# Gated short-convolution layer followed by gated causal attention layer with linear bias

A Trainium2 kernel in Tile, and a series of changes to it. Each change is traced through the code, then its result is given.

The kernel streams 80 weight units from HBM through `raws`, and `split` turns each into a high and a low F32R part (`whi`, `wlo`), so that three matmul products replace one fp32 product. `step` splits the next `AHEAD` units, runs the matmuls of its own unit, and then calls the functions that `at` queued for that unit. The first 32 units feed the convolution gates, the next 8 its output projection, and the last 40 the q, k, v, gate and output projections; the attention of the eight head pairs (`att_s`, `att_t`, `att_v`) is placed between them by `slots`. All PSUM results share eight one-bank slots of tag `mm`, and SBUF is divided among the pools `one`, `rawp`, `wp` and `tp`. Dependencies between engines follow from the tiles that each instruction reads and writes, and a tile whose tag is full waits at its first write until an earlier tile of that tag has no reader left.

## The reference

~~~python
import jax, jax.numpy as jnp
from jax import lax
import numpy as np
D_MODEL = 1024
BATCH = 1
SEQ = 256
DEPTH = 2
N_MIXERS = 2
CONV_WIDTH = D_MODEL
CONV_K = 3
N_HEADS = 16
HEAD_DIM = D_MODEL // N_HEADS
ATTN_WIDTH = N_HEADS * HEAD_DIM
MOBA_BLOCK = 256
MOBA_TOPK = 3
Q_CHUNK = 64
N_CONV_LAYERS = (DEPTH + 1) // 2
N_ATTN_LAYERS = DEPTH // 2
EPS = 1e-6
NEG = -1e30
kernel_name = "hybrid_shortconv_moba_gated"
def rms_norm(x, g):
    x32 = x.astype(jnp.float32)
    y = x32 * lax.rsqrt(jnp.mean(x32 * x32, axis=-1, keepdims=True) + EPS)
    return (y * g.astype(jnp.float32)).astype(x.dtype)
def alibi_slopes(n_heads):
    return jnp.asarray(2.0 ** (-8.0 * np.arange(1, n_heads + 1) / n_heads), dtype=jnp.float32)
def short_conv_mixer(h, w_in, conv_w, w_out):
    S = h.shape[1]
    b_gate, c_gate, xv, z = jnp.split(h @ w_in, 4, axis=-1)
    u = c_gate * xv
    u_pad = jnp.pad(u, ((0, 0), (CONV_K - 1, 0), (0, 0)))
    conv = conv_w[0] * u_pad[:, 0:S]
    for k in range(1, CONV_K):
        conv = conv + conv_w[k] * u_pad[:, k:k + S]
    y = b_gate * conv * jax.nn.silu(z)
    return y @ w_out
def moba_mixer(h, w_in, q_gain, k_gain, w_out):
    Bsz, S, _ = h.shape
    q, k, v, z = jnp.split(h @ w_in, 4, axis=-1)
    def heads(t):
        return t.reshape(Bsz, S, N_HEADS, HEAD_DIM).transpose(0, 2, 1, 3)
    q = rms_norm(heads(q), q_gain) * (HEAD_DIM ** -0.5)
    k = rms_norm(heads(k), k_gain)
    v = heads(v)
    n_blk = -(-S // MOBA_BLOCK)
    s_pad = n_blk * MOBA_BLOCK
    pad = ((0, 0), (0, 0), (0, s_pad - S), (0, 0))
    q, k, v = jnp.pad(q, pad), jnp.pad(k, pad), jnp.pad(v, pad)
    k_blocks = k.reshape(Bsz, N_HEADS, n_blk, MOBA_BLOCK, HEAD_DIM)
    v_blocks = v.reshape(Bsz, N_HEADS, n_blk, MOBA_BLOCK, HEAD_DIM)
    k_mean = jnp.mean(k_blocks.astype(jnp.float32), axis=3).astype(k.dtype)
    topk = min(MOBA_TOPK, n_blk)
    slopes = alibi_slopes(N_HEADS)
    n_chunk = s_pad // Q_CHUNK
    h_ar = jnp.arange(N_HEADS)[:, None, None]
    blk_ar = jnp.arange(n_blk)
    key_off = jnp.arange(MOBA_BLOCK)
    q_off = jnp.arange(Q_CHUNK)
    def chunk(i):
        b = i // n_chunk
        c = i % n_chunk
        t0 = c * Q_CHUNK
        qc = lax.dynamic_slice_in_dim(q[b], t0, Q_CHUNK, axis=1)
        kb = k_blocks[b]
        vb = v_blocks[b]
        q_blk = t0 // MOBA_BLOCK
        t_pos = t0 + q_off
        gate = jnp.einsum('hqd,hnd->hqn', qc, k_mean[b]).astype(jnp.float32)
        gate = jnp.where(blk_ar < q_blk, gate, NEG)
        _, idx = lax.top_k(gate, topk)
        valid = idx < q_blk
        k_sel = kb[h_ar, idx]
        v_sel = vb[h_ar, idx]
        s_past = jnp.einsum('hqd,hqjkd->hqjk', qc, k_sel).astype(jnp.float32)
        past_dist = (t_pos[None, :, None, None] - (idx[..., None] * MOBA_BLOCK + key_off)).astype(jnp.float32)
        s_past = s_past - slopes[:, None, None, None] * past_dist
        s_past = jnp.where(valid[..., None], s_past, NEG)
        k_own = lax.dynamic_index_in_dim(kb, q_blk, axis=1, keepdims=False)
        v_own = lax.dynamic_index_in_dim(vb, q_blk, axis=1, keepdims=False)
        own_dist = t_pos[:, None] - (q_blk * MOBA_BLOCK + key_off)[None, :]
        s_own = jnp.einsum('hqd,hkd->hqk', qc, k_own).astype(jnp.float32)
        s_own = jnp.where(own_dist[None] >= 0,
                          s_own - slopes[:, None, None] * own_dist.astype(jnp.float32)[None], NEG)
        n_past = topk * MOBA_BLOCK
        scores = jnp.concatenate([s_past.reshape(N_HEADS, Q_CHUNK, n_past), s_own], axis=-1)
        p = jax.nn.softmax(scores, axis=-1).astype(v.dtype)
        p_past = p[..., :n_past].reshape(N_HEADS, Q_CHUNK, topk, MOBA_BLOCK)
        p_own = p[..., n_past:]
        return (jnp.einsum('hqjk,hqjkd->hqd', p_past, v_sel)
                + jnp.einsum('hqk,hkd->hqd', p_own, v_own))
    out = lax.map(chunk, jnp.arange(Bsz * n_chunk))
    out = out.reshape(Bsz, n_chunk, N_HEADS, Q_CHUNK, HEAD_DIM).transpose(0, 1, 3, 2, 4)
    out = out.reshape(Bsz, s_pad, ATTN_WIDTH)[:, :S]
    y = out * jax.nn.silu(z)
    return y @ w_out
def setup_inputs(seed: int = 0) -> dict:
    key = jax.random.key(seed)
    ks = jax.random.split(key, 10)
    f32 = jnp.float32
    x = jax.random.normal(ks[0], (BATCH, SEQ, D_MODEL), f32)
    norm_g = 1.0 + 0.02 * jax.random.normal(ks[1], (DEPTH, D_MODEL), f32)
    conv_w_in = jax.random.normal(ks[2], (N_CONV_LAYERS, D_MODEL, 4 * CONV_WIDTH), f32) * D_MODEL ** -0.5
    conv_w = jax.random.normal(ks[3], (N_CONV_LAYERS, CONV_K, CONV_WIDTH), f32) * CONV_K ** -0.5
    conv_w_out = jax.random.normal(ks[4], (N_CONV_LAYERS, CONV_WIDTH, D_MODEL), f32) * CONV_WIDTH ** -0.5
    attn_w_in = jax.random.normal(ks[5], (N_ATTN_LAYERS, D_MODEL, 4 * ATTN_WIDTH), f32) * D_MODEL ** -0.5
    q_norm_g = 1.0 + 0.02 * jax.random.normal(ks[6], (N_ATTN_LAYERS, HEAD_DIM), f32)
    k_norm_g = 1.0 + 0.02 * jax.random.normal(ks[7], (N_ATTN_LAYERS, HEAD_DIM), f32)
    attn_w_out = jax.random.normal(ks[8], (N_ATTN_LAYERS, ATTN_WIDTH, D_MODEL), f32) * ATTN_WIDTH ** -0.5
    return {"x": x, "norm_g": norm_g, "conv_w_in": conv_w_in, "conv_w": conv_w,
            "conv_w_out": conv_w_out, "attn_w_in": attn_w_in, "q_norm_g": q_norm_g,
            "k_norm_g": k_norm_g, "attn_w_out": attn_w_out}
def reference(x, norm_g, conv_w_in, conv_w, conv_w_out, attn_w_in, q_norm_g, k_norm_g, attn_w_out):
    h = x
    for i in range(DEPTH):
        hn = rms_norm(h, norm_g[i])
        j = i // N_MIXERS
        if i % N_MIXERS == 0:
            h = h + short_conv_mixer(hn, conv_w_in[j], conv_w[j], conv_w_out[j])
        else:
            h = h + moba_mixer(hn, attn_w_in[j], q_norm_g[j], k_norm_g[j], attn_w_out[j])
    return h
_drawn_inputs = setup_inputs
def setup_inputs(seed=0):
    import zlib
    import numpy as np
    out = dict(_drawn_inputs(seed))
    spreads = {}
    factors = {'q_norm_g': 8.0, 'k_norm_g': 8.0}
    for name, (base, spread) in spreads.items():
        noise = np.random.default_rng([zlib.crc32(name.encode()), seed]).standard_normal(out[name].shape)
        drawn = base * np.exp(spread * noise) if base else spread * noise
        out[name] = __import__('jax').numpy.asarray(drawn.astype(out[name].dtype))
    for name, factor in factors.items():
        out[name] = (out[name] * factor).astype(out[name].dtype)
    return out
~~~

## The kernel

This version passes the check below.

~~~python
from contextlib import ExitStack
import concourse.bass as bass
import concourse.tile as tile
from concourse import mybir
from concourse._compat import with_exitstack
from concourse.masks import make_identity
F32 = mybir.dt.float32
F32R = mybir.dt.float32r
AF = mybir.ActivationFunctionType
ALU = mybir.AluOpType
AX = mybir.AxisListType
P = 128
S = 256
DM = 1024
KT = DM // P
NH = 16
HD = 64
NPAIR = NH // 2
EPS = 1e-6
MASKED = -1e30 * 2.0**8
BLOCKS = (
    [("ci", 1024, "K"), ("ci", 2048, "F"), ("ci", 0, "F"), ("ci", 3072, "F")]
    + [("ci", 1536, "F"), ("ci", 2560, "F"), ("ci", 512, "F"), ("ci", 3584, "F")]
    + [("co", 0, "K"), ("co", 512, "F")]
    + [("ai", 1024, "K"), ("ai", 0, "K"), ("ai", 2048, "K")]
    + [("ai", 1536, "K"), ("ai", 512, "K"), ("ai", 2560, "K")]
    + [("ai", 3072, "F"), ("ai", 3584, "F")]
    + [("ao", 0, "K"), ("ao", 512, "F")]
)
NU = 80
AHEAD = 3
WARM = 8
@with_exitstack
def hybrid_kernel(
    ctx: ExitStack,
    tc: tile.TileContext,
    xT: bass.AP,
    w: bass.AP,
    small: bass.AP,
    out: bass.AP,
):
    nc = tc.nc
    pe, dve, act, pool = nc.tensor, nc.vector, nc.scalar, nc.gpsimd
    one = ctx.enter_context(tc.tile_pool(name="one", bufs=1))
    rawp = ctx.enter_context(tc.tile_pool(name="rawp", bufs=4))
    wp = ctx.enter_context(tc.tile_pool(name="wp", bufs=AHEAD + 2))
    tp = ctx.enter_context(tc.tile_pool(name="tp", bufs=2))
    psm = ctx.enter_context(tc.tile_pool(name="psm", bufs=8, space=bass.MemoryType.PSUM))
    def bank_m():
        return psm.tile([P, 512], F32, tag="mm", name="mm")
    def bank_a():
        return bank_m()
    act.preload_act_table(AF.Silu)
    sm = one.tile([P, 42], F32, name="sm")
    x_sb = one.tile([P, KT, S], F32, tag="xsz", name="x_sb")
    ident = one.tile([P, P], F32, name="ident")
    ones = one.tile([P, 2], F32, name="ones")
    nhalf = one.tile([P, 8], F32, name="nhalf")
    dist = one.tile([P, S], F32, name="dist")
    g0, g1, taps = sm[:, 0:8], sm[:, 8:16], sm[:, 16:40]
    zero = one.tile([P, 512], mybir.dt.bfloat16, tag="rb", name="zero")
    dve.memset(zero, 0.0)
    idle = psm.tile([P, 512], F32, tag="mm", name="mm")
    for _ in range(WARM):
        pe.matmul(idle, lhsT=zero[:, 0:P], rhs=zero, start=True, stop=True)
    raws, his, los = {}, {}, {}
    def load(g):
        if 2 * g >= NU or g in raws:
            return
        raws[g] = rawp.tile([P, 2, 1024], F32, name="raw")
        if g < 3:
            return
        nc.sync.dma_start(raws[g], w[2 * g : 2 * g + 2].rearrange("u p e -> p u e"))
    def split(u, parts=1):
        if u >= NU or u in his:
            return
        raw = raws[u // 2][:, u % 2, :]
        his[u] = wp.tile([P, 1024], F32R, name="whi")
        los[u] = wp.tile([P, 1024], F32R, name="wlo")
        n = 1024 // parts
        for i in range(parts):
            c = slice(i * n, (i + 1) * n)
            act.copy(his[u][:, c], raw[:, c])
            dve.tensor_sub(los[u][:, c], raw[:, c], his[u][:, c].bitcast(F32))
        if u % 2 == 1:
            load(u // 2 + 4)
    def three(o, wh, wl, x, start, stop):
        pe.matmul(o, lhsT=wh, rhs=x, start=start, stop=stop, skip_group_check=True)
        pe.matmul(o[:, 0:S], lhsT=wl, rhs=x[:, 0, :], start=False, stop=stop, skip_group_check=True)
    def add_halves(o, ps):
        low = tp.tile([P, S], F32, name="low")
        act.copy(low, ps[:, S:512])
        dve.tensor_add(o, ps[:, 0:S], low)
    load(0)
    w0v = raws[0].rearrange("p u (k f) -> p (u k) f", f=512)
    w0s = w[0:2].rearrange("u p (k f) -> p u k f", f=512)
    nc.sync.dma_start(w0v[:, 0, 0:S], w0s[:, 0, 0, 0:S])
    nc.sync.dma_start(x_sb[:, 0, :], xT[:, 0, :])
    pool.dma_start(sm, small)
    nc.sync.dma_start(w0v[:, 0, S:512], w0s[:, 0, 0, S:512])
    for k in range(1, 4):
        nc.sync.dma_start(x_sb[:, k, :], xT[:, k, :])
        nc.sync.dma_start(w0v[:, k, :], w0s[:, k // 2, k % 2, :])
    load(1)
    for i in range(2):
        nc.sync.dma_start(x_sb[:, 4 + 2 * i : 6 + 2 * i, :], xT[:, 4 + 2 * i : 6 + 2 * i, :])
        nc.sync.dma_start(raws[1][:, i, :], w[2 + i])
    load(2)
    for i in range(2):
        nc.sync.dma_start(raws[2][:, i, :], w[4 + i])
    for g in range(3, 4):
        load(g)
    dve.memset(ones, 1.0)
    dve.memset(nhalf, -0.5)
    xs = one.tile([P, KT, 2, S], F32R, name="xs")
    ys = one.tile([P, KT, 2, S], F32R, name="ys")
    ssum = one.tile([P, S], F32, name="ssum")
    def split_x(k):
        act.activation(xs[:, k, 0], x_sb[:, k], AF.Copy, scale=g0[:, k : k + 1])
        dve.scalar_tensor_tensor(
            xs[:, k, 1], x_sb[:, k], g0[:, k : k + 1], xs[:, k, 0].bitcast(F32), op0=ALU.mult, op1=ALU.subtract
        )
    def sumsq(src, k):
        if k == 0:
            pool.tensor_mul(ssum, src, src)
        else:
            sq = tp.tile([P, S], F32, name="sq", bufs=3)
            if k < 5:
                pool.tensor_mul(sq, src, src)
            else:
                act.activation(sq, src, AF.Square)
            pool.tensor_add(ssum, ssum, sq)
    def norm_stats(name, bank):
        v = one.tile([P, 2], F32, name=f"v{name}")
        r = one.tile([P, 2], F32, name=f"r{name}")
        rb = one.tile([P, S], F32, tag="rb", name=f"rb{name}")
        ps = bank()
        for t in range(2):
            pe.matmul(ps[:, 2 * t : 2 * t + 2], lhsT=ssum[:, t * P : (t + 1) * P], rhs=ones, start=True, stop=True)
        dve.tensor_scalar(v, ps[:, 0:4:2], 1.0 / DM, EPS, op0=ALU.mult, op1=ALU.add)
        pool.tensor_tensor(r, v, nhalf[:, 0:2], op=ALU.pow)
        return v, r, rb
    def norm_bcast(r, rb, bank):
        ps = bank()
        for t in range(2):
            pe.matmul(
                ps[:, t * P : (t + 1) * P], lhsT=r[:, t : t + 1].to_broadcast([P, P]), rhs=ident, start=True, stop=True
            )
        act.copy(rb, ps[:, 0:S])
    NT1 = 4
    c2t = one.tile([P, NT1, S], F32, tag="vh", name="c2")
    cvt = one.tile([P, NT1, S], F32, tag="vl", name="cv")
    c2 = [c2t[:, i] for i in range(NT1)]
    cv = [cvt[:, i] for i in range(NT1)]
    up = [one.tile([P, S + 2], F32, name=f"up_{i}") for i in range(2)]
    for i in range(2):
        dve.memset(up[i][:, 0:2], 0.0)
    st = {}
    def ev_c(j, ps):
        add_halves(c2[j % NT1], ps)
        pool.tensor_mul(c2[j % NT1], c2[j % NT1], st["r2"])
    def ev_x(j, ps):
        u, c = up[j % 2], cv[j % NT1]
        add_halves(u[:, 2 : S + 2], ps)
        pool.tensor_mul(u[:, 2 : S + 2], u[:, 2 : S + 2], c2[j % NT1])
        act.activation(c, u[:, 0:S], AF.Copy, scale=taps[:, j : j + 1])
        for i in (1, 2):
            dve.scalar_tensor_tensor(
                c, u[:, i : i + S], taps[:, 8 * i + j : 8 * i + j + 1], c, op0=ALU.mult, op1=ALU.add
            )
    def ev_b(j, ps):
        b = tp.tile([P, S], F32, tag="z", name="b")
        add_halves(b, ps)
        pool.tensor_mul(cv[j % NT1], b, cv[j % NT1])
    def split_y(j, y):
        act.copy(ys[:, j, 0], y)
        dve.tensor_sub(ys[:, j, 1], y, ys[:, j, 0].bitcast(F32))
    def ev_z(j, ps):
        z = tp.tile([P, S], F32, name="z")
        add_halves(z, ps)
        pool.tensor_mul(z, z, st["rb"])
        s = tp.tile([P, S], F32, name="s")
        act.activation(s, z, AF.Silu)
        pool.tensor_mul(s, s, st["rb"])
        y = tp.tile([P, S], F32, name="y")
        pool.tensor_mul(y, s, cv[j % NT1])
        split_y(j, y)
    def mm_f(u, x, joined=False):
        ps = bank_m()
        wh = his[u].rearrange("p (k f) -> p k f", f=P)
        wl = los[u].rearrange("p (k f) -> p k f", f=P)
        for k in range(KT):
            if not joined:
                three(ps, wh[:, k], wl[:, k], x[:, k], k == 0, k == KT - 1)
                continue
            for i, (a, b) in enumerate(((wh, 0), (wh, 1), (wl, 0))):
                last = k == KT - 1 and i == 2
                pe.matmul(ps[:, 0:S], lhsT=a[:, k], rhs=x[:, k, b], start=(k == 0 and i == 0), stop=last)
        return ps
    def mm_k(u, kp, banks, x, ks=(0, 1)):
        wh = his[u].rearrange("p (k f) -> p k f", f=512)
        wl = los[u].rearrange("p (k f) -> p k f", f=512)
        for kk in ks:
            k = 2 * kp + kk
            for f in range(4):
                c = slice(f * P, (f + 1) * P)
                three(banks[f], wh[:, kk, c], wl[:, kk, c], x[:, k], k == 0, k == KT - 1)
    def mm_t(u, kp, banks, x):
        wh = his[u].rearrange("p (k f) -> p k f", f=512)
        wl = los[u].rearrange("p (k f) -> p k f", f=512)
        for kk in range(2):
            k = 2 * kp + kk
            for t in range(2):
                c = slice(t * P, (t + 1) * P)
                o, a, b = banks[t], x[:, k, 0, c], x[:, k, 1, c]
                pe.matmul(o, lhsT=a, rhs=wh[:, kk], start=(k == 0), stop=False)
                pe.matmul(o, lhsT=a, rhs=wl[:, kk], start=False, stop=False)
                pe.matmul(o, lhsT=b, rhs=wh[:, kk], start=False, stop=(k == KT - 1))
    h1 = one.tile([P, KT, S], F32, name="h1")
    gg = one.tile([P, 1], F32, name="gg")
    epsv = one.tile([P, 2], F32, name="epsv")
    def ev_h1(j, ps):
        dve.tensor_add(h1[:, j], ps[:, 0:S], x_sb[:, j])
        dve.tensor_add(h1[:, j], ps[:, S:512], h1[:, j])
        act.activation(xs[:, j, 0], h1[:, j], AF.Copy, scale=g1[:, j : j + 1])
        dve.scalar_tensor_tensor(
            xs[:, j, 1], h1[:, j], g1[:, j : j + 1], xs[:, j, 0].bitcast(F32), op0=ALU.mult, op1=ALU.subtract
        )
        sumsq(h1[:, j], j)
    def ev_gate(j, ps):
        z = tp.tile([P, S], F32, name="z")
        add_halves(z, ps)
        pool.tensor_mul(z, z, st["rb"])
        s = tp.tile([P, S], F32, name="s")
        act.activation(s, z, AF.Silu)
        y = tp.tile([P, S], F32, name="y")
        dve.tensor_mul(y, s, st["av"][:, j])
        split_y(j, y)
    kn = {}
    def ev_qk(name, t, ps):
        sq = tp.tile([P, 512], F32, name="sqk")
        act.activation(sq, ps, AF.Square)
        ss = tp.tile([P, 8], F32, name="ss")
        dve.tensor_reduce(ss, sq.rearrange("p (h d) -> p h d", d=HD), axis=AX.X, op=ALU.add)
        dve.tensor_scalar(ss, ss, 1.0 / HD, epsv[:, t : t + 1], op0=ALU.mult, op1=ALU.add)
        rk = tp.tile([P, 8], F32, name="rk")
        pool.tensor_tensor(rk, ss, nhalf, op=ALU.pow)
        n = tp.tile([P, 512], F32, name="kn")
        dve.tensor_mul(
            n.rearrange("p (h d) -> p h d", d=HD),
            ps.rearrange("p (h d) -> p h d", d=HD),
            rk[:, :, None].to_broadcast([P, 8, HD]),
        )
        kn[name, t] = n
    def tr_qk(name, half, t):
        n = kn.pop((name, t))
        ps = bank_a()
        for i in range(4):
            pe.transpose(ps[:, i * P : (i + 1) * P], n[:, i * P : (i + 1) * P], ident)
        psv = ps.rearrange("p (j t) -> p j t", t=P)
        ts = slice(t * P, (t + 1) * P)
        if t == 0:
            st[name, half] = one.tile([P, 2, 4, S], F32R, tag=f"{name}T", name=f"{name}T")
            if name == "k":
                st["kl", half] = one.tile([P, 4, S], F32R, tag="kl", name="kl")
        both = st[name, half]
        for s in range(2):
            r, r2 = slice(s * HD, s * HD + HD), slice(HD - s * HD, P - s * HD)
            hi = both[r, s, :, ts]
            if name == "k":
                act.activation(hi, psv[r], AF.Copy, scale=gg[r])
                dve.scalar_tensor_tensor(
                    st["kl", half][r, :, ts], psv[r], gg[r], hi.bitcast(F32), op0=ALU.mult, op1=ALU.subtract
                )
                pool.tensor_copy(both[r2, s, :, ts], hi.bitcast(F32))
            else:
                act.copy(hi, psv[r])
                dve.tensor_sub(both[r2, s, :, ts], psv[r], hi.bitcast(F32))
    def ev_v(half, t, ps):
        if t == 0:
            st["vh", half] = one.tile([P, 2, 512], F32R, tag="vh", name="vh")
            st["vl", half] = one.tile([P, 2, 512], F32R, tag="vl", name="vl")
        vh, vl = st["vh", half], st["vl", half]
        act.activation(vh[:, t], ps, AF.Copy, scale=st["r"][:, t : t + 1])
        dve.scalar_tensor_tensor(
            vl[:, t], ps, st["r"][:, t : t + 1], vh[:, t].bitcast(F32), op0=ALU.mult, op1=ALU.subtract
        )
    biases, probs, pts = {}, {}, {}
    def make_bias(j):
        b = tp.tile([P, 2, S], F32, name="bias", bufs=3)
        for s in range(2):
            slope = 2.0 ** (-8.0 * (2 * j + s + 1) / NH)
            pool.tensor_scalar(b[:, s], dist, slope, 1.0, op0=ALU.mult, op1=ALU.mult)
        biases[j] = b
    def att_s(j):
        sc = [bank_a(), bank_a()]
        half, jj = j // 4, j % 4
        k, q, kl = st["k", half], st["q", half], st["kl", half]
        for q0, k1, c0 in ((0, P, 0), (P, S, P)):
            for s in range(2):
                o = sc[s][:, c0 : c0 + k1]
                pe.matmul(o, lhsT=q[:, s, jj, q0 : q0 + P], rhs=k[:, s, jj, 0:k1], start=True, stop=False)
            for s in range(2):
                r = slice(s * HD, s * HD + HD)
                o = sc[s][:, c0 : c0 + k1]
                pe.matmul(o, lhsT=q[r, s, jj, q0 : q0 + P], rhs=kl[r, jj, 0:k1], start=False, stop=True)
        b = biases.pop(j)
        sums = tp.tile([P, 4], F32, name="sums")
        rs = tp.tile([P, 4], F32, name="rs")
        nm = tp.tile([P, 4], F32, name="nm")
        pr = []
        for s in range(2):
            neg = tp.tile([P, 384], F32, name="neg")
            p = tp.tile([P, 384], F32, name="prob", bufs=4)
            for t, (c, bc) in enumerate(((slice(0, P), slice(P, S)), (slice(P, 384), slice(0, S)))):
                i = 2 * s + t
                dve.tensor_tensor_reduce(
                    out=neg[:, c], in0=sc[s][:, c], in1=b[:, s, bc], scale=-1.0, scalar=3.0e38,
                    op0=ALU.add, op1=ALU.min, accum_out=nm[:, i : i + 1],
                )
                act.activation(
                    p[:, c], neg[:, c], AF.Exp, bias=nm[:, i : i + 1], scale=-1.0, accum_out=sums[:, i : i + 1]
                )
            pr.append(p)
        dve.reciprocal(rs, sums)
        for s in range(2):
            for t, c in enumerate((slice(0, P), slice(P, 384))):
                i = 2 * s + t
                dve.tensor_scalar(pr[s][:, c], pr[s][:, c], rs[:, i : i + 1], None, op0=ALU.mult)
        probs[j] = pr
        if j + 2 < NPAIR:
            make_bias(j + 2)
    def att_t(j):
        pr = probs.pop(j)
        ph = tp.tile([P, 2, 384], F32R, name="ph")
        pl = tp.tile([P, 2, 384], F32R, name="pl")
        for s in range(2):
            ps = bank_a()
            for i in range(3):
                c = slice(i * P, (i + 1) * P)
                pe.transpose(ps[:, c], pr[s][:, c], ident)
            act.copy(ph[:, s], ps[:, 0:384])
            dve.tensor_sub(pl[:, s], ps[:, 0:384], ph[:, s].bitcast(F32))
        pts[j] = ph, pl
    def att_v(j):
        ph, pl = pts.pop(j)
        ps = bank_a()
        o = ps.rearrange("p (s q) -> p s q", q=S)
        c = slice((j % 4) * P, (j % 4 + 1) * P)
        vh, vl = st["vh", j // 4], st["vl", j // 4]
        passes = ((vh, ph), (vh, pl), (vl, ph))
        for i, (a, b) in enumerate(passes):
            pe.matmul(o, lhsT=a[:, 0, c], rhs=b[:, :, 0:S], start=(i == 0), stop=False, skip_group_check=True)
        for i, (a, b) in enumerate(passes):
            pe.matmul(
                o[:, :, P:S], lhsT=a[:, 1, c], rhs=b[:, :, S:384], start=False, stop=(i == 2), skip_group_check=True
            )
        for s in range(2):
            r = slice(s * HD, s * HD + HD)
            dve.tensor_copy(st["av"][r, j, :], o[r, s, :])
    after = {}
    def at(u, f, *a):
        after.setdefault(u, []).append((f, a))
    def step(u, f, *a):
        for v in range(u + 1, u + AHEAD + 1):
            split(v, 2 if v < 4 else 1)
        r = f(u, *a)
        for g, b in after.pop(u, []):
            g(*b)
        return r
    split(0, 4)
    split_x(0)
    split_x(1)
    split(1, 2)
    u = 0
    banks = [bank_a() for _ in range(4)]
    for k in range(KT):
        sumsq(x_sb[:, k], k)
    pool.iota(dist, pattern=[[1, S]], base=-P, channel_multiplier=-1, allow_small_or_imprecise_dtypes=True)
    pool.affine_select(
        dist, dist, pattern=[[-1, S]], base=P, channel_multiplier=1, compare_op=ALU.is_ge, fill=MASKED
    )
    make_identity(nc, ident)
    for kp in range(4):
        for k in (2 * kp + 2, 2 * kp + 3):
            if k < KT:
                split_x(k)
        step(u, mm_k, kp, banks, xs)
        u += 1
    def stats1():
        st["v"], st["r"], st["rb"] = norm_stats("0", bank_m)
    def bcast1():
        norm_bcast(st["r"], st["rb"], bank_m)
        st["r2"] = one.tile([P, S], F32, name="r2")
        dve.tensor_mul(st["r2"], st["rb"], st["rb"])
    for b in range(1, 8):
        half, kind = b // 4, b % 4
        for f in range(4):
            j = 4 * half + f
            ps = step(u, mm_f, xs)
            if b == 1:
                if f == 0:
                    stats1()
                    late = [ps]
                elif f == 1:
                    bcast1()
                    for i in range(4):
                        ev_c(i, banks[i])
                    ev_x(0, late[0])
                    ev_x(1, ps)
                else:
                    ev_x(j, ps)
            else:
                (ev_c, ev_x, ev_b, ev_z)[kind](j, ps)
            u += 1
    banks = [bank_a() for _ in range(4)]
    for kp in range(4):
        step(u, mm_k, kp, banks, ys)
        u += 1
    for j in range(4):
        ev_h1(j, banks[j])
    for j in range(4, 8):
        ps = step(u, mm_f, ys)
        ev_h1(j, ps)
        u += 1
    def stats2():
        st["v"], st["r"], st["rb"] = norm_stats("1", bank_a)
        dve.tensor_scalar(epsv, st["v"], EPS, None, op0=ALU.mult)
        dve.tensor_mul(gg, sm[:, 40:41], sm[:, 41:42])
        dve.tensor_scalar(gg, gg, HD**-0.5, None, op0=ALU.mult)
        make_bias(0)
        make_bias(1)
    st["av"] = one.tile([P, KT, S], F32, tag="xsz", name="av")
    slots = [
        (8, tr_qk, ("k", 0, 0)),
        (8, tr_qk, ("k", 0, 1)),
        (9, tr_qk, ("q", 0, 0)),
        (9, tr_qk, ("q", 0, 1)),
        (11, att_s, (0,)),
        (12, att_t, (0,)),
        (13, att_s, (1,)),
        (13, att_s, (2,)),
        (14, att_t, (1,)),
        (16, att_t, (2,)),
        (16, att_v, (0,)),
        (16, att_s, (3,)),
        (17, tr_qk, ("k", 1, 0)),
        (17, tr_qk, ("k", 1, 1)),
        (17, att_v, (1,)),
        (17, att_v, (2,)),
        (18, att_t, (3,)),
        (22, tr_qk, ("q", 1, 0)),
        (22, tr_qk, ("q", 1, 1)),
        (22, att_v, (3,)),
        (22, att_s, (4,)),
        (23, att_s, (5,)),
        (24, att_t, (4,)),
        (26, att_t, (5,)),
        (26, att_s, (6,)),
        (26, att_s, (7,)),
        (27, att_v, (4,)),
        (27, att_v, (5,)),
        (28, att_t, (6,)),
        (29, att_t, (7,)),
        (30, att_v, (6,)),
        (31, att_v, (7,)),
    ]
    for i, f, j in slots:
        at(u + i, f, *j)
    at(u + 2, stats2)
    at(u + 3, lambda: norm_bcast(st["r"], st["rb"], bank_a))
    for half in range(2):
        for name in ("k", "q", "v"):
            banks = [bank_m(), bank_m()]
            for kp in range(4):
                step(u, mm_t, kp, banks, xs) if kp < 3 else None
                if kp == 3:
                    last = after.pop(u, [])
                    step(u, mm_t, kp, banks, xs)
                    for t in range(2):
                        if name == "v":
                            ev_v(half, t, banks[t])
                        else:
                            ev_qk(name, t, banks[t])
                    for g, b in last:
                        g(*b)
                u += 1
    for j in range(8):
        ps = step(u, mm_f, xs)
        ev_gate(j, ps)
        u += 1
    def ev_out(j, ps):
        ot = tp.tile([P, S], F32, tag="sq", name="ot", bufs=3)
        dve.tensor_add(ot, ps[:, 0:S], h1[:, j])
        if j < KT - 1:
            dve.tensor_add(ot, ps[:, S:512], ot)
        nc.sync.dma_start(out[:, j, :], ot)
    banks = [bank_a() for _ in range(4)]
    for kp in range(4):
        step(u, mm_k, kp, banks, ys)
        u += 1
    for j in range(4):
        ev_out(j, banks[j])
    for j in range(4, 8):
        ps = step(u, mm_f, ys, j == KT - 1)
        ev_out(j, ps)
        u += 1
def kernel(x, norm_g, conv_w_in, conv_w, conv_w_out, attn_w_in, q_norm_g, k_norm_g, attn_w_out):
    import numpy as np
    import concourse.bacc as bacc
    from concourse.bass_utils import run_bass_kernel_spmd
    mats = {"ci": conv_w_in[0], "co": conv_w_out[0], "ai": attn_w_in[0], "ao": attn_w_out[0]}
    pieces = []
    for name, c0, how in BLOCKS:
        m = np.asarray(mats[name])
        if how == "F":
            b = m[:, c0 : c0 + 512].reshape(KT, P, 4, P).transpose(2, 1, 0, 3)
            pieces.append(b.reshape(4, P, 1024))
        else:
            b = m[:, c0 : c0 + 512].reshape(4, 2, P, 512).transpose(0, 2, 1, 3)
            pieces.append(b.reshape(4, P, 1024))
    cols = lambda a: np.asarray(a).reshape(KT, P).T
    dup = lambda a: np.concatenate([np.asarray(a), np.asarray(a)]).reshape(P, 1)
    arrays = {
        "in_xT_dram": np.ascontiguousarray(np.asarray(x)[0].T.reshape(KT, P, S).transpose(1, 0, 2)),
        "in_w_dram": np.ascontiguousarray(np.concatenate(pieces)),
        "in_small_dram": np.ascontiguousarray(
            np.concatenate(
                [cols(norm_g[0]), cols(norm_g[1])]
                + [cols(conv_w[0][i]) for i in range(3)]
                + [dup(q_norm_g[0]), dup(k_norm_g[0])],
                axis=1,
            )
        ),
    }
    nc = bacc.Bacc("TRN2", target_bir_lowering=False, num_devices=1)
    args = [nc.dram_tensor(n, a.shape, mybir.dt.from_np(a.dtype), kind="ExternalInput").ap() for n, a in arrays.items()]
    out = nc.dram_tensor("out_0_dram", (P, KT, S), F32, kind="ExternalOutput").ap()
    with tile.TileContext(nc) as tc:
        hybrid_kernel(tc, *args, out)
    r = run_bass_kernel_spmd(nc, [arrays], core_ids=[0])
    o = np.asarray(r.results[0]["out_0_dram"])
    return np.ascontiguousarray(o.transpose(1, 0, 2).reshape(DM, S).T)[None]
~~~

## The check

Each version is built for the chip and then run in the instruction-level simulator with its race detector on. The run must end, and the outputs must be finite and agree with the reference within bounds. A version can fail by a data race (a PSUM bank conflict among them), a semaphore race, a deadlock, NaN or inf, wrong values, a read of memory that it has not written, or a refusal by the build. The simulator fills memory that was never written with NaN and refuses most reads of bytes that still belong to an earlier tile. Tile gives a tile its slot at its first write; tiles of one tag take their slots in the order in which the code first writes them, while other ready work may be reordered; a deadlock over slots is found when the kernel is built.

## Change 1, to the kernel above

~~~diff
--- before.py
+++ after.py
@@ -28,7 +28,7 @@
     + [("ao", 0, "K"), ("ao", 512, "F")]
 )
 NU = 80
-AHEAD = 3
+AHEAD = 4
 WARM = 8
 @with_exitstack
 def hybrid_kernel(
~~~

The change raises `AHEAD` from 3 to 4, so `step` splits weights one unit further ahead and `wp` gets six slots each for `whi` and `wlo`. Two things are to be checked: whether all SBUF pools still fit in a partition with the larger `wp`, and whether each `raws` tile that `split` reads has had its load issued by `load` before that earlier split.

`wp` holds `whi` and `wlo`, each `[P, 1024]` of four bytes, in `bufs=AHEAD + 2` slots: 2 x 6 x 4 = 48 KiB. `rawp` takes 4 x 8 = 32 KiB. `one`, with tiles padded to 32 bytes, takes 83 KiB: `xs` and `ys` 16 each, `x_sb`, `h1`, `kT` and `qT` 8 each, `vh`, `vl` and `kl` 4 each, 7 for the rest. `tp` asks for 46.3125 KiB: `ph`, `pl`, `bias` and `prob` 6 each, `sqk` and `kn` 4 each, `sq` and `neg` 3 each, `low`, `z`, `s` and `y` 2 each, 0.3125 of small tiles.

The Trainium skill's page "SBUF — State Buffer" leaves about 208 KiB of a partition usable. 83 + 32 + 48 = 163 KiB precede `tp`, so about 45 KiB remain for 46.3125. The pool cannot be placed.

Groups 0 to 3 are loaded at the start, and odd `split(u)` calls `load(u // 2 + 4)`. Group g is issued in `split(2g - 7)`, ahead of its reader `split(2g)`. That place holds, but the build refuses the pools.

Verdict: the build refuses it.

Result: the version was refused by the build.

~~~text
ValueError: Not enough space for pool "tp" with 46.3125 kb per partition, max_allocated=0 in MemoryType.SB. There was 44.84375 kb per partition left
  Pool allocated at kernel.py:47
  line 540, in kernel: hybrid_kernel(tc, *args, out)
~~~

## Change 2, to the kernel above

~~~diff
--- before.py
+++ after.py
@@ -148,10 +148,9 @@
             )
         act.copy(rb, ps[:, 0:S])
     NT1 = 4
-    c2t = one.tile([P, NT1, S], F32, tag="vh", name="c2")
-    cvt = one.tile([P, NT1, S], F32, tag="vl", name="cv")
-    c2 = [c2t[:, i] for i in range(NT1)]
-    cv = [cvt[:, i] for i in range(NT1)]
+    tmp = one.tile([P, 2 * NT1, S], F32, tag="v", name="tmp")
+    c2 = [tmp[:, i] for i in range(NT1)]
+    cv = [tmp[:, NT1 + i] for i in range(NT1)]
     up = [one.tile([P, S + 2], F32, name=f"up_{i}") for i in range(2)]
     for i in range(2):
         dve.memset(up[i][:, 0:2], 0.0)
@@ -278,13 +277,11 @@
                 dve.tensor_sub(both[r2, s, :, ts], psv[r], hi.bitcast(F32))
     def ev_v(half, t, ps):
         if t == 0:
-            st["vh", half] = one.tile([P, 2, 512], F32R, tag="vh", name="vh")
-            st["vl", half] = one.tile([P, 2, 512], F32R, tag="vl", name="vl")
-        vh, vl = st["vh", half], st["vl", half]
-        act.activation(vh[:, t], ps, AF.Copy, scale=st["r"][:, t : t + 1])
-        dve.scalar_tensor_tensor(
-            vl[:, t], ps, st["r"][:, t : t + 1], vh[:, t].bitcast(F32), op0=ALU.mult, op1=ALU.subtract
-        )
+            st["v", half] = one.tile([P, 2, 8, 2, HD], F32R, tag="v", name="v")
+        v, r = st["v", half][:, t], st["r"][:, t : t + 1]
+        hi, lo, psv = v[:, :, 0], v[:, :, 1], ps.rearrange("p (h d) -> p h d", d=HD)
+        act.activation(hi, psv, AF.Copy, scale=r)
+        dve.scalar_tensor_tensor(lo, psv, r, hi.bitcast(F32), op0=ALU.mult, op1=ALU.subtract)
     biases, probs, pts = {}, {}, {}
     def make_bias(j):
         b = tp.tile([P, 2, S], F32, name="bias", bufs=3)
@@ -332,32 +329,28 @@
             make_bias(j + 2)
     def att_t(j):
         pr = probs.pop(j)
-        ph = tp.tile([P, 2, 384], F32R, name="ph")
-        pl = tp.tile([P, 2, 384], F32R, name="pl")
+        pt = tp.tile([P, 2, 2, 384], F32R, name="pt")
         for s in range(2):
             ps = bank_a()
             for i in range(3):
                 c = slice(i * P, (i + 1) * P)
                 pe.transpose(ps[:, c], pr[s][:, c], ident)
-            act.copy(ph[:, s], ps[:, 0:384])
-            dve.tensor_sub(pl[:, s], ps[:, 0:384], ph[:, s].bitcast(F32))
-        pts[j] = ph, pl
+            act.copy(pt[:, s, 0], ps[:, 0:384])
+            dve.tensor_sub(pt[:, s, 1], ps[:, 0:384], pt[:, s, 0].bitcast(F32))
+        pts[j] = pt
     def att_v(j):
-        ph, pl = pts.pop(j)
-        ps = bank_a()
-        o = ps.rearrange("p (s q) -> p s q", q=S)
-        c = slice((j % 4) * P, (j % 4 + 1) * P)
-        vh, vl = st["vh", j // 4], st["vl", j // 4]
-        passes = ((vh, ph), (vh, pl), (vl, ph))
-        for i, (a, b) in enumerate(passes):
-            pe.matmul(o, lhsT=a[:, 0, c], rhs=b[:, :, 0:S], start=(i == 0), stop=False, skip_group_check=True)
-        for i, (a, b) in enumerate(passes):
-            pe.matmul(
-                o[:, :, P:S], lhsT=a[:, 1, c], rhs=b[:, :, S:384], start=False, stop=(i == 2), skip_group_check=True
-            )
+        pt, v, av = pts.pop(j), st["v", j // 4], st["av"]
         for s in range(2):
-            r = slice(s * HD, s * HD + HD)
-            dve.tensor_copy(st["av"][r, j, :], o[r, s, :])
+            ps = bank_a()
+            o = ps.rearrange("p (i q) -> p i q", q=S)
+            h = (j % 4) * 2 + s
+            w0, w1 = (v[:, t, h].rearrange("p i d -> p (i d)") for t in range(2))
+            pe.matmul(o, lhsT=w0, rhs=pt[:, s, :, 0:S], start=True, stop=False, skip_group_check=True)
+            pe.matmul(o[:, :, P:S], lhsT=w1, rhs=pt[:, s, :, S:384], start=False, stop=True, skip_group_check=True)
+            low = tp.tile([P, S], F32, name="low")
+            act.copy(low[0:HD], ps[HD:P, 0:S])
+            dve.tensor_add(low[0:HD], ps[0:HD, 0:S], low[0:HD])
+            dve.tensor_add(av[s * HD : s * HD + HD, j], ps[0:HD, S:512], low[0:HD])
     after = {}
     def at(u, f, *a):
         after.setdefault(u, []).append((f, a))
~~~

The change stores V's high and low halves side by side per head in one `v` tile, merges `ph` and `pl` into `pt`, and reworks `att_v` to run per head. Two things are to be checked: whether `v[:, t, h]` flattens to 128 columns holding that head's high then low half, and whether the terms from `ps` reach the right rows of `av` through `low[0:HD]`.

`ev_v` fills `[P, 2, 8, 2, HD]`: t, head, high or low, column. `hi` and `lo` step 128 elements per head and 1 per column, two free dimensions each. `v[:, t, h]` is 2 x 64 contiguous elements, and the rearrange makes one run of 128, high in columns 0:64, low in 64:128. `h = (j % 4) * 2 + s` runs from 0 to 7, the order in which `psv` cuts the 512 columns. The operand is the wanted one.

The first matmul, with `start=True`, writes all 512 columns of `ps` for keys 0 to 127. The second, with `start=False`, adds keys 128 to 255 into columns 128:256 and 384:512, whose written-bits are set, so it accumulates. Rows 0:64 hold high V times high P in `0:S` and times low P in `S:512`; rows 64:128 hold low V times high P in `0:S`.

`low[0:HD]` copies the last of these and adds the first. The final add puts the total into rows `s * HD` to `s * HD + HD` of `av` at `j`, head 2j + s. Only written rows of `low` are read. `tmp` shares the slot of tag `v`, and its last reader, `ev_z(7)`, feeds the `ys` on which `ev_v` depends. At offset 16 the q `mm_t` and the waiting `att_t(2)` hold two banks each, so `att_v(0)` gets its two.

Verdict: it passes the check.

Result: the version passed the check.

## Change 3, to the kernel above

~~~diff
--- before.py
+++ after.py
@@ -148,10 +148,9 @@
             )
         act.copy(rb, ps[:, 0:S])
     NT1 = 4
-    c2t = one.tile([P, NT1, S], F32, tag="vh", name="c2")
-    cvt = one.tile([P, NT1, S], F32, tag="vl", name="cv")
-    c2 = [c2t[:, i] for i in range(NT1)]
-    cv = [cvt[:, i] for i in range(NT1)]
+    tmp = one.tile([P, 2 * NT1, S], F32, tag="v", name="tmp")
+    c2 = [tmp[:, i] for i in range(NT1)]
+    cv = [tmp[:, NT1 + i] for i in range(NT1)]
     up = [one.tile([P, S + 2], F32, name=f"up_{i}") for i in range(2)]
     for i in range(2):
         dve.memset(up[i][:, 0:2], 0.0)
@@ -260,22 +259,17 @@
         psv = ps.rearrange("p (j t) -> p j t", t=P)
         ts = slice(t * P, (t + 1) * P)
         if t == 0:
-            st[name, half] = one.tile([P, 2, 4, S], F32R, tag=f"{name}T", name=f"{name}T")
-            if name == "k":
-                st["kl", half] = one.tile([P, 4, S], F32R, tag="kl", name="kl")
-        both = st[name, half]
-        for s in range(2):
-            r, r2 = slice(s * HD, s * HD + HD), slice(HD - s * HD, P - s * HD)
-            hi = both[r, s, :, ts]
-            if name == "k":
-                act.activation(hi, psv[r], AF.Copy, scale=gg[r])
-                dve.scalar_tensor_tensor(
-                    st["kl", half][r, :, ts], psv[r], gg[r], hi.bitcast(F32), op0=ALU.mult, op1=ALU.subtract
-                )
-                pool.tensor_copy(both[r2, s, :, ts], hi.bitcast(F32))
-            else:
-                act.copy(hi, psv[r])
-                dve.tensor_sub(both[r2, s, :, ts], psv[r], hi.bitcast(F32))
+            for c in "hl":
+                st[name + c, half] = one.tile([P, 4, S], F32R, tag=f"{name}T{c}", name=f"{name}T{c}")
+        hi, lo = st[name + "h", half], st[name + "l", half]
+        if name == "k":
+            act.activation(hi[:, :, ts], psv, AF.Copy, scale=gg)
+            dve.scalar_tensor_tensor(
+                lo[:, :, ts], psv, gg, hi[:, :, ts].bitcast(F32), op0=ALU.mult, op1=ALU.subtract
+            )
+        else:
+            act.copy(hi[:, :, ts], psv)
+            dve.tensor_sub(lo[:, :, ts], psv, hi[:, :, ts].bitcast(F32))
     def ev_v(half, t, ps):
         if t == 0:
             st["vh", half] = one.tile([P, 2, 512], F32R, tag="vh", name="vh")
@@ -294,16 +288,20 @@
         biases[j] = b
     def att_s(j):
         sc = [bank_a(), bank_a()]
-        half, jj = j // 4, j % 4
-        k, q, kl = st["k", half], st["q", half], st["kl", half]
+        half = j // 4
+        kh, kl, qh, ql = (st[n, half] for n in ("kh", "kl", "qh", "ql"))
+        passes = ((qh, kh), (qh, kl), (ql, kh))
         for q0, k1, c0 in ((0, P, 0), (P, S, P)):
-            for s in range(2):
-                o = sc[s][:, c0 : c0 + k1]
-                pe.matmul(o, lhsT=q[:, s, jj, q0 : q0 + P], rhs=k[:, s, jj, 0:k1], start=True, stop=False)
-            for s in range(2):
-                r = slice(s * HD, s * HD + HD)
-                o = sc[s][:, c0 : c0 + k1]
-                pe.matmul(o, lhsT=q[r, s, jj, q0 : q0 + P], rhs=kl[r, jj, 0:k1], start=False, stop=True)
+            for i, (a, b) in enumerate(passes):
+                for s in range(2):
+                    r = slice(s * HD, s * HD + HD)
+                    pe.matmul(
+                        sc[s][:, c0 : c0 + k1],
+                        lhsT=a[r, j % 4, q0 : q0 + P],
+                        rhs=b[r, j % 4, 0:k1],
+                        start=(i == 0),
+                        stop=(i == 2),
+                    )
         b = biases.pop(j)
         sums = tp.tile([P, 4], F32, name="sums")
         rs = tp.tile([P, 4], F32, name="rs")
@@ -432,14 +430,14 @@
         make_bias(1)
     st["av"] = one.tile([P, KT, S], F32, tag="xsz", name="av")
     slots = [
-        (8, tr_qk, ("k", 0, 0)),
-        (8, tr_qk, ("k", 0, 1)),
+        (7, tr_qk, ("k", 0, 0)),
+        (7, tr_qk, ("k", 0, 1)),
         (9, tr_qk, ("q", 0, 0)),
         (9, tr_qk, ("q", 0, 1)),
         (11, att_s, (0,)),
         (12, att_t, (0,)),
-        (13, att_s, (1,)),
-        (13, att_s, (2,)),
+        (12, att_s, (1,)),
+        (12, att_s, (2,)),
         (14, att_t, (1,)),
         (16, att_t, (2,)),
         (16, att_v, (0,)),
~~~

The change keeps q and k as separate high and low tiles, computes scores in three 64-row passes, moves `c2` and `cv` into `tmp` under tag `v`, and advances four slots. Two things are to be checked: whether the pools fit in SBUF with `tmp` no longer sharing `vh` and `vl`, and whether the passes' flags accumulate all three products in each region of `sc`.

`one` now holds `xs` and `ys` at 16 KiB each, `x_sb` and `h1` at 8, `tmp` at 8 x 256 x 4 bytes = 8, `vh` and `vl` at 4, `kTh`, `kTl`, `qTh` and `qTl` at 4, and 7 of smaller tiles: 87 KiB. `rawp` takes 32, `wp` 2 x 5 x 4 = 40, `tp` 46.3125. The sum is 205.3125 KiB out of about 208. The pools fit.

`att_s` runs `i` = 0, 1, 2 on one region before the next region begins. `i` = 0 has `start=True` and overwrites; the other two add. Both regions, columns 0:128 and 128:384, lie in one bank. The Trainium skill's page "PSUM — Partial Sum Buffer" says that such a start clears the bank's written-bits and not its data, so the finished first region keeps its sums. `sc[0]` and `sc[1]` are separate banks. High-high, high-low and low-high all arrive.

The advanced slots find their inputs: `tr_qk("k", 0, 0)` at 7 follows `stats2` at 2 and `ev_qk` at 3, and `att_s(2)` takes `prob` slots that `att_t(0)`, ahead of it, has read.

Verdict: it passes the check.

Result: the version passed the check.

## Change 4, on top of change 3

~~~diff
--- before.py
+++ after.py
@@ -28,7 +28,7 @@
     + [("ao", 0, "K"), ("ao", 512, "F")]
 )
 NU = 80
-AHEAD = 3
+AHEAD = 4
 WARM = 8
 @with_exitstack
 def hybrid_kernel(
@@ -148,9 +148,10 @@
             )
         act.copy(rb, ps[:, 0:S])
     NT1 = 4
-    tmp = one.tile([P, 2 * NT1, S], F32, tag="v", name="tmp")
-    c2 = [tmp[:, i] for i in range(NT1)]
-    cv = [tmp[:, NT1 + i] for i in range(NT1)]
+    c2t = one.tile([P, NT1, S], F32, tag="vh", name="c2")
+    cvt = one.tile([P, NT1, S], F32, tag="vl", name="cv")
+    c2 = [c2t[:, i] for i in range(NT1)]
+    cv = [cvt[:, i] for i in range(NT1)]
     up = [one.tile([P, S + 2], F32, name=f"up_{i}") for i in range(2)]
     for i in range(2):
         dve.memset(up[i][:, 0:2], 0.0)
~~~

The change raises `AHEAD` to 4 and moves `c2` and `cv` from `tmp` back into tiles under tags `vh` and `vl`. Two things are to be checked: whether the larger `wp` fits in SBUF beside the split q and k tiles, and whether the last uses of `c2` and `cv` release their slots before `ev_v` first writes `vh` and `vl`.

`wp` becomes 2 x 6 x 4 = 48 KiB. `one` loses the 8 KiB of `tmp`, because `c2t` and `cvt`, 4 x 256 x 4 bytes = 4 KiB each, share the slots of `vh` and `vl`. It holds `xs` and `ys` at 16, `x_sb` and `h1` at 8, `kTh`, `kTl`, `qTh`, `qTl`, `vh` and `vl` at 4, and 7 of smaller tiles: 79 KiB. With `rawp` at 32 and `tp` at 46.3125 the total is 205.3125 KiB out of about 208. The pools fit.

`c2` is read last in `ev_x(7)` and `cv` in `ev_z(7)` by `pool.tensor_mul(y, s, cv[j % NT1])`. `ev_v(0, 0, ...)` writes `vh` and `vl` first at unit 40 + 11 = 51. Its bank comes from `xs`, written out of `h1`, which needs all eight blocks of `ys`, and those need every `y` and so every `cv` and `c2`. Both slots are therefore free by data dependence alone.

The next tile pair of the tags, for half 1, is written at offset 23, and `att_v(3)`, the last reader of half 0, stands at 22. Neither slot is asked for ahead of its release.

Verdict: it passes the check.

Result: the version passed the check.

## Change 5, on top of change 2

~~~diff
--- before.py
+++ after.py
@@ -28,7 +28,7 @@
     + [("ao", 0, "K"), ("ao", 512, "F")]
 )
 NU = 80
-AHEAD = 3
+AHEAD = 4
 WARM = 8
 @with_exitstack
 def hybrid_kernel(
~~~

The change raises `AHEAD` from 3 to 4, which adds one slot each to `whi` and `wlo` and makes `step` split one unit further ahead. Two things are to be checked: whether the rotation of `raws`, `whi` and `wlo` slots stays free of a cyclic wait, and whether `wp` at six buffers fits in SBUF with the `v` and `pt` tiles.

`whi` and `wlo` rotate through six slots each. At unit u `step` calls `split(u + 4)`, which takes the slot of unit u - 2, and that unit is read last by the matmuls of its own step, two steps back. `raws` has four slots: group g takes the slot of group g - 4, read last by `split(2g - 7)`, and that same call issues `load(g)` behind its reads. Each of these slots is given up by work traced ahead of the request, so no circle of waits exists.

`wp` at six buffers takes 2 x 6 x 4 = 48 KiB and `rawp` 32. `one` holds `xs` and `ys` at 16 KiB, `x_sb`, `h1`, `kT`, `qT` and `v` at 8, `kl` at 4, and 7 of smaller tiles: 83. `tp` holds `pt` at 2 x 6 = 12, `bias` and `prob` at 6, `sqk` and `kn` at 4, `sq` and `neg` at 3, `low`, `z`, `s` and `y` at 2, and 0.3125 of small tiles: 46.3125.

About 208 KiB are usable. 83 + 32 + 48 leave about 45 for `tp`, which is short by more than 1 KiB. The build refuses the pools.

Verdict: the build refuses it.

Result: the version was refused by the build.

~~~text
ValueError: Not enough space for pool "tp" with 46.3125 kb per partition, max_allocated=0 in MemoryType.SB. There was 44.84375 kb per partition left
  Pool allocated at kernel.py:47
  line 533, in kernel: hybrid_kernel(tc, *args, out)
~~~

## Change 6, on top of change 4

~~~diff
--- before.py
+++ after.py
@@ -28,7 +28,7 @@
     + [("ao", 0, "K"), ("ao", 512, "F")]
 )
 NU = 80
-AHEAD = 4
+AHEAD = 3
 WARM = 8
 @with_exitstack
 def hybrid_kernel(
@@ -442,27 +442,27 @@
         (14, att_t, (1,)),
         (16, att_t, (2,)),
         (16, att_v, (0,)),
-        (16, att_s, (3,)),
+        (16, att_v, (1,)),
         (17, tr_qk, ("k", 1, 0)),
         (17, tr_qk, ("k", 1, 1)),
-        (17, att_v, (1,)),
         (17, att_v, (2,)),
+        (17, att_s, (3,)),
         (18, att_t, (3,)),
-        (22, tr_qk, ("q", 1, 0)),
-        (22, tr_qk, ("q", 1, 1)),
-        (22, att_v, (3,)),
+        (20, att_v, (3,)),
+        (21, tr_qk, ("q", 1, 0)),
+        (21, tr_qk, ("q", 1, 1)),
         (22, att_s, (4,)),
-        (23, att_s, (5,)),
-        (24, att_t, (4,)),
+        (22, att_s, (5,)),
+        (23, att_t, (4,)),
+        (25, att_v, (4,)),
         (26, att_t, (5,)),
         (26, att_s, (6,)),
         (26, att_s, (7,)),
-        (27, att_v, (4,)),
-        (27, att_v, (5,)),
         (28, att_t, (6,)),
         (29, att_t, (7,)),
-        (30, att_v, (6,)),
-        (31, att_v, (7,)),
+        (29, att_v, (5,)),
+        (29, att_v, (6,)),
+        (30, att_v, (7,)),
     ]
     for i, f, j in slots:
         at(u + i, f, *j)
~~~

The change lowers `AHEAD` to 3 and reorders the attention slots, putting `att_s(3)` after the second half's `tr_qk` for k and `att_v(5)` after `att_t(7)`. Two things are to be checked: whether `kTh` and `kTl` of the first half can be released so that `tr_qk` proceeds, and whether `att_t(7)` can obtain `ph` and `pl` slots still held for `att_v(5)`.

`kTh` and `kTl` have one slot each. At offset 17 the first writes of `tr_qk("k", 1, 0)` wait for half 0's tiles, whose last reader, `att_s(3)`, is traced two entries behind `tr_qk("k", 1, 1)`. `att_s(3)` needs half 0's four tiles, bias 3 from `att_s(1)`, `prob` slots that `att_t(1)` freed at 14, and two banks. Both `tr_qk` hold two banks of finished transposes and the q `mm_t` two, so four of eight remain. Nothing of half 1 is needed, and ready work may pass a waiting write. `att_s(3)` runs, its matmuls release both tiles, and `tr_qk` proceeds.

`ph` and `pl` have two slots each. `att_v(4)` at 25 frees pair 4's for `att_t(6)` at 28. `att_t(7)` at 29 needs pair 5's and holds two banks while `act.copy(ph[:, s], ps[:, 0:384])` waits. `att_v(5)`, next in the list, needs pair 5's tiles from 26, `vh` and `vl` from 23 and one of six banks. None comes from `att_t(7)`, so its matmuls run and free the slots.

Verdict: it passes the check.

Result: the version passed the check.

## Change 7, on top of change 2

~~~diff
--- before.py
+++ after.py
@@ -436,27 +436,27 @@
         (14, att_t, (1,)),
         (16, att_t, (2,)),
         (16, att_v, (0,)),
-        (16, att_s, (3,)),
+        (16, att_v, (1,)),
         (17, tr_qk, ("k", 1, 0)),
         (17, tr_qk, ("k", 1, 1)),
-        (17, att_v, (1,)),
         (17, att_v, (2,)),
+        (17, att_s, (3,)),
         (18, att_t, (3,)),
-        (22, tr_qk, ("q", 1, 0)),
-        (22, tr_qk, ("q", 1, 1)),
-        (22, att_v, (3,)),
+        (20, att_v, (3,)),
+        (21, tr_qk, ("q", 1, 0)),
+        (21, tr_qk, ("q", 1, 1)),
         (22, att_s, (4,)),
-        (23, att_s, (5,)),
-        (24, att_t, (4,)),
+        (22, att_s, (5,)),
+        (23, att_t, (4,)),
+        (25, att_v, (4,)),
         (26, att_t, (5,)),
         (26, att_s, (6,)),
         (26, att_s, (7,)),
-        (27, att_v, (4,)),
-        (27, att_v, (5,)),
         (28, att_t, (6,)),
         (29, att_t, (7,)),
-        (30, att_v, (6,)),
-        (31, att_v, (7,)),
+        (29, att_v, (5,)),
+        (29, att_v, (6,)),
+        (30, att_v, (7,)),
     ]
     for i, f, j in slots:
         at(u + i, f, *j)
~~~

The change reorders the attention slots: `att_s(3)` now follows the second half's `tr_qk` for k, and several `att_v` and `att_t` calls move. Two things are to be checked: whether `att_t(7)` can obtain a `pt` slot when `att_v(5)` is traced after it, and whether `att_s(3)` can finish with the first half's `kT` and `kl` while their successors wait.

`pt` has two slots, taken in the order of the pairs. `att_v(4)` at 25 frees pair 4's for `att_t(6)` at 28. `att_t(7)` at 29 needs pair 5's, whose reader `att_v(5)` is traced right behind it. `act.copy(pt[:, s, 0], ps[:, 0:384])` waits, with two `mm` banks of finished transposes. `att_v(5)` needs pair 5's `pt` from 26, half 1's `v` from 23, and two of the other six banks, one of which holds the gate product of offset 29. None of these waits for `att_t(7)`. Ready work may pass the waiting copy, so `att_v(5)` reads, the slot comes free and `att_t(7)` goes on.

At 17 `tr_qk("k", 1, 0)` and `tr_qk("k", 1, 1)` stand ahead of `att_s(3)`. Their writes wait for the single slots of `kT` and `kl` and hold two banks; the `mm_t` of q holds two more. `att_s(3)` reads half 0's `k`, `q` and `kl`, bias 3, and takes `prob` slots freed by `att_t(1)` at 14. Its two banks come from the other four. It needs nothing of half 1, so its matmuls run and release both tiles.

Verdict: it passes the check.

Result: the version passed the check.

## Change 8, on top of change 4

~~~diff
--- before.py
+++ after.py
@@ -431,8 +431,8 @@
         make_bias(1)
     st["av"] = one.tile([P, KT, S], F32, tag="xsz", name="av")
     slots = [
-        (7, tr_qk, ("k", 0, 0)),
-        (7, tr_qk, ("k", 0, 1)),
+        (8, tr_qk, ("k", 0, 0)),
+        (8, tr_qk, ("k", 0, 1)),
         (9, tr_qk, ("q", 0, 0)),
         (9, tr_qk, ("q", 0, 1)),
         (11, att_s, (0,)),
@@ -442,27 +442,27 @@
         (14, att_t, (1,)),
         (16, att_t, (2,)),
         (16, att_v, (0,)),
-        (16, att_s, (3,)),
+        (16, att_v, (1,)),
         (17, tr_qk, ("k", 1, 0)),
         (17, tr_qk, ("k", 1, 1)),
-        (17, att_v, (1,)),
         (17, att_v, (2,)),
+        (17, att_s, (3,)),
         (18, att_t, (3,)),
-        (22, tr_qk, ("q", 1, 0)),
-        (22, tr_qk, ("q", 1, 1)),
-        (22, att_v, (3,)),
+        (20, att_v, (3,)),
+        (21, tr_qk, ("q", 1, 0)),
+        (21, tr_qk, ("q", 1, 1)),
         (22, att_s, (4,)),
-        (23, att_s, (5,)),
-        (24, att_t, (4,)),
+        (22, att_s, (5,)),
+        (23, att_t, (4,)),
+        (25, att_v, (4,)),
         (26, att_t, (5,)),
         (26, att_s, (6,)),
         (26, att_s, (7,)),
-        (27, att_v, (4,)),
-        (27, att_v, (5,)),
         (28, att_t, (6,)),
         (29, att_t, (7,)),
-        (30, att_v, (6,)),
-        (31, att_v, (7,)),
+        (29, att_v, (5,)),
+        (29, att_v, (6,)),
+        (30, att_v, (7,)),
     ]
     for i, f, j in slots:
         at(u + i, f, *j)
~~~

The change returns the first half's `tr_qk` for k to offset 8 and reorders the later attention slots, leaving `AHEAD` at 4. Two things are to be checked: whether `att_s(3)` can release `kTh` and `kTl` although the second half's `tr_qk` is traced first, and whether `att_t(7)` can obtain `ph` and `pl` slots before `att_v(5)` is traced.

`tr_qk("k", 1, 0)` at offset 17 is the first writer of half 1's `kTh` and `kTl`, one slot each. Half 0's tiles are read by `att_s(0)` to `att_s(3)`, and the last stands behind it at 17. `att_s(3)` consumes half 0's `kh`, `kl`, `qh` and `ql`; q's half 1 is not written until 21. Its `prob` slots were read by `att_t(1)` at 14, and bias 3 dates from `att_s(1)`. Two transposed banks and the two of `mm_t` leave four of eight for its two. It is ready while the writes wait, so it passes them and frees both slots.

`att_t(7)` and `att_v(5)` both stand at 29, in that order. `ph` and `pl` have two slots, so pair 7 waits for pair 5. `att_v(5)` reads pair 5's tiles and half 1's `vh` and `vl`, all written by offset 26, into one bank; the waiting pair 7 holds two. It runs and releases the slots.

At offset 8 `tr_qk("k", 0, 0)` reads `kn` of k, and its transposes free the slot that q's `ev_qk` at 7 waits for.

Verdict: it passes the check.

Result: the version passed the check.

## Change 9, on top of change 4

~~~diff
--- before.py
+++ after.py
@@ -442,27 +442,27 @@
         (14, att_t, (1,)),
         (16, att_t, (2,)),
         (16, att_v, (0,)),
-        (16, att_s, (3,)),
+        (16, att_v, (1,)),
         (17, tr_qk, ("k", 1, 0)),
         (17, tr_qk, ("k", 1, 1)),
-        (17, att_v, (1,)),
         (17, att_v, (2,)),
+        (17, att_s, (3,)),
         (18, att_t, (3,)),
-        (22, tr_qk, ("q", 1, 0)),
-        (22, tr_qk, ("q", 1, 1)),
-        (22, att_v, (3,)),
+        (20, att_v, (3,)),
+        (21, tr_qk, ("q", 1, 0)),
+        (21, tr_qk, ("q", 1, 1)),
         (22, att_s, (4,)),
-        (23, att_s, (5,)),
-        (24, att_t, (4,)),
+        (22, att_s, (5,)),
+        (23, att_t, (4,)),
+        (25, att_v, (4,)),
         (26, att_t, (5,)),
         (26, att_s, (6,)),
         (26, att_s, (7,)),
-        (27, att_v, (4,)),
-        (27, att_v, (5,)),
         (28, att_t, (6,)),
         (29, att_t, (7,)),
-        (30, att_v, (6,)),
-        (31, att_v, (7,)),
+        (29, att_v, (5,)),
+        (29, att_v, (6,)),
+        (30, att_v, (7,)),
     ]
     for i, f, j in slots:
         at(u + i, f, *j)
~~~

The change reorders only the later attention slots, with `att_s(3)` after the second half's `tr_qk` for k and `att_v(5)` after `att_t(7)`. Two things are to be checked: whether every `mm` bank needed by `att_s(3)` and `att_v(5)` can be had while earlier-traced writes wait, and whether `kTh`, `kTl`, `ph` and `pl` are released without a cyclic wait.

At offset 17 the q `mm_t` keeps two `mm` banks open until 19. `tr_qk("k", 1, 0)` and `tr_qk("k", 1, 1)` take one each, `att_v(2)` one, `att_s(3)` two: seven of eight. The bank of `att_v(2)` is emptied by its two `dve.tensor_copy` calls, which need no later work. At 29 the gate product takes one bank, `att_t(7)` two, `att_v(5)` one, `att_v(6)` one: five. Both calls get their banks.

`kTh` and `kTl` have one slot each. The k writes of half 1 wait for `att_s(3)`, the last reader of half 0. `att_s(3)` waits for half 0's k and q, written at 7 and 9, for bias 3, and for `prob` slots read by `att_t(1)` at 14. None of these leads back to half 1, so it runs past the waiting writes and frees the slots.

`ph` and `pl` have two slots each. `att_t(7)` waits for pair 5; `att_v(5)` waits for `att_t(5)` at 26 and `ev_v` at 23, both traced ahead of it. No edge returns to `att_t(7)`, so neither wait closes a circle.

Verdict: it passes the check.

Result: the version passed the check.

## Change 10, on top of change 2

~~~diff
--- before.py
+++ after.py
@@ -148,9 +148,10 @@
             )
         act.copy(rb, ps[:, 0:S])
     NT1 = 4
-    tmp = one.tile([P, 2 * NT1, S], F32, tag="v", name="tmp")
-    c2 = [tmp[:, i] for i in range(NT1)]
-    cv = [tmp[:, NT1 + i] for i in range(NT1)]
+    c2t = one.tile([P, NT1, S], F32, tag="vh", name="c2")
+    cvt = one.tile([P, NT1, S], F32, tag="vl", name="cv")
+    c2 = [c2t[:, i] for i in range(NT1)]
+    cv = [cvt[:, i] for i in range(NT1)]
     up = [one.tile([P, S + 2], F32, name=f"up_{i}") for i in range(2)]
     for i in range(2):
         dve.memset(up[i][:, 0:2], 0.0)
~~~

The change splits `tmp` back into `c2t` under tag `vh` and `cvt` under tag `vl`, while V stays in the `v` tile under tag `v`. Two things are to be checked: whether the pools fit in SBUF now that `c2t` and `cvt` no longer share a slot with `v`, and whether `c2` and `cv` index their tiles consistently in `ev_c`, `ev_x`, `ev_b` and `ev_z`.

`c2t` and `cvt` are `[P, NT1, S]`, 4 x 256 x 4 bytes = 4 KiB each, under the tags `vh` and `vl`. No other tile uses these tags here: `ev_v` writes `st["v", half]`, 2 x 8 x 2 x 64 x 4 bytes = 8 KiB, under `v`. `one` thus holds three tags with 16 KiB where one shared slot of 8 served. Its sum is `xs` and `ys` at 16, `x_sb`, `h1`, `kT`, `qT` and `v` at 8, `kl`, `vh` and `vl` at 4, and 7 of smaller tiles: 91 KiB.

`rawp` takes 32 and `wp` 2 x 5 x 4 = 40, so 163 KiB precede `tp`. The Trainium skill's page "SBUF — State Buffer" puts the usable space at about 208 KiB, which leaves about 45. `tp`, with `pt` at 12 KiB, needs 46.3125. It cannot be placed.

The indexing is in order: `c2` and `cv` are lists of four `[P, S]` views, and `ev_c`, `ev_x`, `ev_b` and `ev_z` all use `j % NT1`. The build refuses the version for space alone.

Verdict: the build refuses it.

Result: the version was refused by the build.

~~~text
ValueError: Not enough space for pool "tp" with 46.3125 kb per partition, max_allocated=0 in MemoryType.SB. There was 44.84375 kb per partition left
  Pool allocated at kernel.py:47
  line 534, in kernel: hybrid_kernel(tc, *args, out)
~~~
